# A change to a kernel

A Trainium2 kernel in raw Bass. Each change is traced through the code before it is run; then its result is given, and at the end why.

## The inputs

From the reference program:

~~~python
D_MODEL = 2048
BATCH = 1
SEQ = 512
DEPTH = 1
CHUNK = 64
N_BRANCH = 4
BRANCH_W = D_MODEL // 4
GMLP_BLOCK = 128
GMLP_GROUPS = 4
GMLP_GW = BRANCH_W // GMLP_GROUPS
HEAD_DIM = 64
N_Q_HEADS = BRANCH_W // HEAD_DIM
N_KV_HEADS = 2
Q_PER_KV = N_Q_HEADS // N_KV_HEADS
WINDOW = 128
WIN_CHUNKS = WINDOW // CHUNK
POOL_WINDOWS = (2, 4, 8, 16)
POOL_GROUPS = 4
POOL_GW = BRANCH_W // POOL_GROUPS
POOL_OUT_GW = D_MODEL // POOL_GROUPS
CONV_W = 31
D_FF = -(-8 * D_MODEL // (3 * 256)) * 256
IN_A = 2 * BRANCH_W
IN_B_Q = N_Q_HEADS * HEAD_DIM
IN_B_KV = N_KV_HEADS * HEAD_DIM
IN_B = IN_B_Q + 2 * IN_B_KV
IN_C = BRANCH_W
IN_D = 2 * BRANCH_W
D_IN = IN_A + IN_B + IN_C + IN_D
NEG = float(np.finfo(np.float32).min)
kernel_name = "hybrid_gated_parallel_mixers_chunk_causal"
_drawn_inputs = setup_inputs
def setup_inputs(seed: int = 0) -> dict:
    key = jax.random.key(seed)
    ks = jax.random.split(key, 32)
    L, D = DEPTH, D_MODEL
    def nrm(k, shape, scale):
        return jax.random.normal(k, shape, jnp.float32) * scale
    def gain(k, shape):
        return 1.0 + nrm(k, shape, 0.05)
    return {
        "x": nrm(ks[0], (BATCH, SEQ, D), 1.0),
        "norm_mix_pre": gain(ks[1], (L, D)),
        "norm_mix_post": gain(ks[2], (L, D)),
        "norm_ffn_pre": gain(ks[3], (L, D)),
        "norm_ffn_post": gain(ks[4], (L, D)),
        "w_in": nrm(ks[5], (L, D, D_IN), D ** -0.5),
        "a_vnorm_g": gain(ks[6], (L, BRANCH_W)),
        "a_vnorm_b": nrm(ks[7], (L, BRANCH_W), 0.02),
        "a_w_s": nrm(ks[8], (L, GMLP_GROUPS, GMLP_BLOCK, GMLP_BLOCK), GMLP_BLOCK ** -0.5),
        "a_b_s": gain(ks[9], (L, GMLP_GROUPS, GMLP_BLOCK)),
        "a_w_out": nrm(ks[10], (L, BRANCH_W, D), BRANCH_W ** -0.5),
        "b_sinks": nrm(ks[11], (L, N_Q_HEADS), 0.5),
        "b_w_out": nrm(ks[12], (L, BRANCH_W, D), BRANCH_W ** -0.5),
        "c_w_map": nrm(ks[13], (L, POOL_GROUPS, POOL_GW, POOL_OUT_GW), POOL_GW ** -0.5),
        "c_scale": gain(ks[14], (L, D)),
        "d_w_dw": nrm(ks[15], (L, CONV_W, BRANCH_W), CONV_W ** -0.5),
        "d_b_dw": nrm(ks[16], (L, BRANCH_W), 0.02),
        "d_ln_g": gain(ks[17], (L, BRANCH_W)),
        "d_ln_b": nrm(ks[18], (L, BRANCH_W), 0.02),
        "d_w_out": nrm(ks[19], (L, BRANCH_W, D), BRANCH_W ** -0.5),
        "w_gate": nrm(ks[20], (L, N_BRANCH, D, D), D ** -0.5),
        "b_gate": nrm(ks[21], (L, N_BRANCH, D), 0.02),
        "w_o": nrm(ks[22], (L, D, D), D ** -0.5),
        "w_ffn_in": nrm(ks[23], (L, D, 2 * D_FF), D ** -0.5),
        "w_ffn_out": nrm(ks[24], (L, D_FF, D), D_FF ** -0.5),
    }
def setup_inputs(seed=0):
    import zlib
    import numpy as np
    out = dict(_drawn_inputs(seed))
    spreads = {}
    factors = {'a_vnorm_g': 3.343,
     'a_vnorm_b': 8.0,
     'a_b_s': 3.03,
     'b_sinks': 8.0,
     'd_b_dw': 3.766,
     'd_ln_g': 2.732,
     'd_ln_b': 8.0,
     'b_gate': 8.0}
    for name, (base, spread) in spreads.items():
        noise = np.random.default_rng([zlib.crc32(name.encode()), seed]).standard_normal(out[name].shape)
        drawn = base * np.exp(spread * noise) if base else spread * noise
        out[name] = __import__('jax').numpy.asarray(drawn.astype(out[name].dtype))
    for name, factor in factors.items():
        out[name] = (out[name] * factor).astype(out[name].dtype)
    return out
~~~

## The kernel

This version passes the check below. Parts that the changes do not touch are left out, as marked.

~~~python
from contextlib import ExitStack
import numpy as np
import concourse.bass as bass
from concourse import mybir
F32 = mybir.dt.float32
F16 = mybir.dt.float16
I32 = mybir.dt.int32
ALU = mybir.AluOpType
ACT = mybir.ActivationFunctionType
AX = mybir.AxisListType
P = 128
D = 2048
S = 512
HS = S // 2
KT = D // P
KP = KT // 2
BW = 512
BT = BW // P
NB = S // P
# ... lines 20 to 28 left out
DVE_ADDS = ((6, 10, 2, 0), (7, 12, 4, 0))
POOL_ADDS = ((0, 0, 4, 1), (1, 4, 4, 1), (3, 12, 4, 1), (5, 4, 4, 0))
PE_ADDS = ((2, 8, 2, 1), (2, 10, 2, 1), (4, 0, 2, 0), (4, 2, 2, 0), (6, 8, 2, 0))
# ... lines 32 to 34 left out
FFN_BANK = (0, 2, 4, 0)
GATE_BANK = (0, 0, 2, 0)
WSCALE = 256.0
UNSCALE = 1.0 / WSCALE
UW = KP * P
STAGES, RING = 8, 4
SU = 7
N_IN = 13
# ... lines 43 to 56 stand in the diff
U_FS = U_F + 4 * (PLAIN_FFN - 1)
# ... lines 58 to 67 stand in the diff
    for w in widths:
        FREED.append(len(UNIT_AT) + 1)
        UNIT_AT.append(len(FREED) - 1)
        UNIT_W.append(w)
        UNIT_SUMS.append(0)
def strassen_units(cs, width=UW, order=range(7)):
    u, q = len(UNIT_AT), len(FREED)
    UNIT_AT.extend([(q, q + 2, q + 2, q, q + 1, q + 3, q + 3)[i] for i in order])
    UNIT_SUMS.extend([(0, 0, 4 * cs + 2, 4 * cs + 3, 4 * cs + 1, 0, 4 * cs + 4)[i] for i in order])
    UNIT_W.extend((width,) * SU)
# ... lines 78 to 88 stand in the diff
for c in range(PLAIN_O, PAIRS):
    if c >= PAIRS - 4:
        plain_units((UW,))
    assert len(UNIT_AT) == O_UNIT[c]
    strassen_units(CS_O + c - PLAIN_O)
assert len(UNIT_AT) == U_F
for _ in range(PLAIN_FFN - 1):
# ... lines 96 to 111 left out
DONE = [None] * U_END
FIRST_FFN = [(E_UNIT + [U_F + i for i in range(4)])[n] for n in (0, 4, 1, 5, 2, 3, 6, 7)]
for n, u in enumerate([u for u in range(U_F) if u not in E_UNIT] + FIRST_FFN + list(range(U_F + 4, U_END))):
    DONE[u] = n + 1
RING_UNITS = [u for u in range(U_END) if u not in E_UNIT]
WSLOT, WPREV = {u: n % RING for n, u in enumerate(RING_UNITS)}, dict(zip(RING_UNITS[RING:], RING_UNITS))
V_PRE, V_POST, V_FPRE, V_FPOST, V_CS = 0, KT, 2 * KT, 3 * KT, 4 * KT
V_BG = 5 * KT
V_DW = V_BG + 4 * KT
V_DB = V_DW + CONV_W * BT
V_LG = V_DB + BT
V_LB = V_LG + BT
NV = V_LB + BT
R_VG, R_VB, R_BS, R_SK = 0, BW, 2 * BW, 3 * BW
# ... lines 126 to 132 stand in the diff
    def up(self):
        self.n += 1
        return self.n
# ... lines 136 to 139 left out
def block_program(nc, x, w_in, w_gate, w_branch, w_c, w_o, w_ffn_in, w_ffn_out, vecs_d, rows_d, ws_d,
                  out, x2_spill, t_spill, y_spill):
    with ExitStack() as ctx:
# ... lines 143 to 147 left out
        b2 = BT * S
        stage = sb("stage", [P, STAGES, UW], F32)
        wq = sb("wq", [P, RING, 2, UW], F16)
        region_t = sb("region_t", [P, K2], F32)
        region_f = sb("region_f", [P, K2 + K2 + K2 // 2 + K2], F32)
        work = sb("work", [P, 2304], F32)
        vecs = sb("vecs", [P, NV], F32)
# ... lines 155 to 169 left out
        def view(region, start, n, dt, pattern=None, **sizes):
            v = region[:, start:start + n]
            if dt != F32:
                v = v.bitcast(dt)
            return v.rearrange(pattern, **sizes) if pattern else v
        H, O, E, X = 0, K2, 2 * K2, 2 * K2 + K2 // 2
# ... lines 176 to 192 left out
        sig1_0 = view(region_f, E_UP, S, F32)
        acc = view(region_f, E + 6 * S, 2 * S, F32, "p (t s) -> p t s", t=2)
        t_m = [view(region_f, i, 2 * S, F32, "p (q s) -> p q s", q=4) for i in (E, E + 2 * S, E + 4 * S)]
        wq_e = view(region_f, E, K2 // 2, F16, "p (u l n) -> p u l n", u=4, l=2)
        x_in = view(region_f, X, K2, F32, "p (k s) -> p k s", k=KT)
        conv = view(region_f, X, b2, F32, "p (k s) -> p k s", k=BT)
        c_x = conv
# ... lines 200 to 206 stand in the diff
        h2 = merged
        f = view(region_f, 0, FP * 3 * HS, F16, "p (i q l s) -> p i q l s", i=FP, q=3, l=2)
        FREE = FP * 3 * HS
        f_pair = [view(region_f, FREE + j * 5 * HS, 5 * HS, F32, "p (q s) -> p q s", q=5) for j in range(2)]
        f_sums = view(region_f, FREE + 10 * HS, 4 * HS, F16, "p (q l s) -> p q l s", q=4, l=2)
        f_sums_words = view(region_f, FREE + 10 * HS, 4 * HS, F32, "p (q s) -> p q s", q=4)
# ... lines 213 to 217 left out
        tset = view(region_t, 0, K2, F16, "p (q i l s) -> p q i l s", q=4, i=KP, l=2)
# ... lines 219 to 244 left out
        x_landed = [sem(f"x_landed{i}") for i in range(PAIRS)]
# ... lines 246 to 255 left out
        hi_ready, lo_ready, sums_made, unit_done = sem("hi_ready"), sem("lo_ready"), sem("sums_made"), sem("unit_done")
        copied, c_read, sig_ready, sig_used = sem("copied"), sem("c_read"), sem("sig_ready"), sem("sig_used")
        t_made, t_hi, t_lo, v_made = sem("t_made"), sem("t_hi"), sem("t_lo"), sem("v_made")
        evicted0, evicted1 = sem("evicted0"), sem("evicted1")
        x_squared, sq_ready, sq_used = sem("x_squared"), sem("sq_ready"), sem("sq_used")
        sum_ready, rms_ready, rinv_ready = sem("sum_ready"), sem("rms_ready"), sem("rinv_ready")
        irms_ready, rinv_copied = sem("irms_ready"), sem("rinv_copied")
        h_hi, h_lo, rinv_scaled = sem("h_hi"), sem("h_lo"), sem("rinv_scaled")
# ... lines 264 to 273 left out
        pv_done, b_hi, b_lo = sem("pv_done"), sem("b_hi"), sem("b_lo")
        qk_lo, vt_lo, pt_lo = sem("qk_lo"), sem("vt_lo"), sem("pt_lo")
        av_done, av_used, lnvar_ready, lnstd_ready, vn_ready, sv_done, au_ready, a_hi, a_lo = (
            sem(n) for n in ("av_done", "av_used", "lnvar_ready", "lnstd_ready", "vn_ready",
                             "sv_done", "au_ready", "a_hi", "a_lo"))
# ... lines 279 to 290 left out
        act_step, dve_step, pool_step = sem("act_step"), sem("dve_step"), sem("pool_step")
        last_squares = [[src[:, t * HS:t * HS + HS] for t in (1, 0)] for src in (rinv_sb, o_square)]
        def part(tiles, first, n, half):
# ... lines 294 to 299 stand in the diff
        @block.sync
        def _(sp):
            def load(q, src, width=UW):
                if PREV[q] is not None:
                    sp.wait_ge(lo_ready, FREED[PREV[q]])
                sp.dma_start(stage[:, SLOT[q], 0:width], src).then_inc(landed[SLOT[q]], 16)
            sp.dma_start(vecs[:, :], vecs_d).then_inc(vecs_landed, 16)
            for i in range(PAIRS):
                sp.dma_start(x_in[:, 2 * i:2 * i + 2, :], x[:, 2 * i:2 * i + 2, :]).then_inc(x_landed[i], 16)
# ... lines 309 to 311 left out
                load(q, w_in[q])
            sp.dma_start(rows, rows_d.partition_broadcast(P)).then_inc(rows_landed, 16)
# ... lines 314 to 324 stand in the diff
                        load(q + 4, w_branch[jj, j if j < 3 else 0])
                    q += 5
            for c in range(PAIRS):
                if c == PLAIN_O:
                    sp.wait_ge(unit_done, U_O)
                    for r in range(2):
# ... lines 331 to 353 left out
            def bring_sums(p, q):
                first = PIECE_AT[p]
# ... lines 356 to 393 left out
            def bring_x2(r, u):
                sp.wait_ge(x2_spilled, 128)
                sp.wait_ge(unit_done, DONE[u])
                some = slice(8 * (r % 2), 8 * (r % 2) + 8)
# ... lines 398 to 437 left out
        def _(pool):
# ... lines 439 to 501 left out
            for i, first, n, half in POOL_ADDS:
                pool.wait_ge(y_scaled, i + 1)
                some = x2_part(first, n, half)
                nc.gpsimd.tensor_tensor(some, some, part(ffn, first, n, half), ALU.add).then_inc(y_pool, 1)
        @block.scalar
        def _(act):
# ... lines 508 to 571 left out
            def exp_part(m):
                act.wait_ge(s_shift, m + 1)
                if m:
                    nc.scalar.activation(prob, prob, ACT.Exp).then_inc(exp_ready, 2)
                else:
                    act.wait_ge(consts_ready, 2)
                    own, next_ = prob[:, :, 0:CHUNK], prob[:, :, CHUNK:2 * CHUNK]
                    nc.scalar.activation(own, own, ACT.Exp).then_inc(exp_ready, 1)
                    nc.scalar.activation(next_, next_, ACT.Exp, bias=no_first).then_inc(exp_ready, 1)
                nc.scalar.activation(smax[:, 1, :], smax[:, 1, :], ACT.Exp).then_inc(exp_ready, 1)
            def evict_prob_t(m):
                act.wait_ge(pt_done, m + 1)
                if m >= 1:
                    act.wait_ge(pv_done, m)
                nc.scalar.activation(prob_t[:, :, 0, :], prob_t_banks, ACT.Copy).then_inc(pt_ready, 1)
            def heads_high(m):
                act.wait_ge(pv_done, m + 1)
                nc.scalar.activation(b_out[:, :, 0, m * P:m * P + P],
                                     psum[:, 6, :].rearrange("p (k q) -> p k q", k=4), ACT.Copy).then_inc(b_hi, 1)
            def attention_highs(k):
                if k in HEADS_AT:
# ... lines 593 to 605 stand in the diff
                    nc.scalar.activation(squares, conv[:, :, :], ACT.Square).then_inc(csq_ready, 1)
                if k in (20, 21):
                    act.wait_ge(cnorm_ready, 1)
                    for i in range(2 * (k - 20), 2 * (k - 20) + 2):
                        nc.scalar.activation(conv[:, i, :], conv[:, i, :], ACT.Silu,
                                             scale=vecs[:, V_LG + i:V_LG + i + 1],
                                             bias=vecs[:, V_LB + i:V_LB + i + 1]).then_inc(silu_ready, 1)
                if k == 21:
                    act.wait_ge(silu_ready, BT)
                    nc.scalar.activation(d_out[:, :, 0, :], conv[:, :, :], ACT.Copy).then_inc(d_hi, 1)
                if k == 24:
                    act.wait_ge(lnvar_ready, NB)
# ... lines 618 to 625 stand in the diff
            def finish(n, t):
                if C_B + 2 < n < C_C or n < C_B + 3 and (n >= C_B or t):
                    act.wait_ge(evicted1 if t else evicted0, n + 1)
# ... lines 629 to 632 left out
                elif n < C_B + 3:
                    i = 2 * (n - C_B) + t
                    if i <= BT:
                        dst = query[:, i, 0, :] if i < BT else key[:, 0, :]
                        nc.scalar.activation(dst, squares[:, i % BT, :], ACT.Copy).then_inc(qk_hi, 1)
                elif n < C_C:
# ... lines 639 to 644 stand in the diff
                attention_highs(2 * n)
                if 2 <= n < N_IN - 1:
# ... lines 647 to 685 stand in the diff
                for t in range(2):
                    nc.scalar.activation(merged[:, :, t, jj, 0, :], acc[:, t, :].rearrange("p (h s) -> p h s", h=2),
                                         ACT.Copy).then_inc(m_hi, 1)
            def keep_product(u, cs, i):
                act.wait_ge(unit_done, DONE[u])
                if cs >= 1:
# ... lines 692 to 699 stand in the diff
                keep_product(u + 2, cs, 0)
                if j == 0:
                    merged_high(jj - 1)
# ... lines 703 to 708 left out
                nc.scalar.activation(cb[:, 1, :], cb[:, 1, :], ACT.Sigmoid, bias=vecs[:, col + 1:col + 2]).then_inc(sig_ready, 1)
                hi(u + 10)
# ... lines 711 to 718 stand in the diff
                nc.scalar.activation(tset[:, :, i, 0, :], t_m[i % 3], ACT.Copy).then_inc(t_hi, 1)
            act.wait_ge(unit_done, DONE[U_O - 4])
# ... lines 721 to 723 left out
            def norm_tile(u, dst, gain, j, sums):
                t = j % 2
                act.wait_ge(unit_done, DONE[u])
                if t == 0 and sums > 0:
                    act.wait_ge(osq_used, 2 * sums)
                nc.scalar.activation(squares[:, t, :], psum[:, t, :], ACT.Square, scale=UNSCALE).then_inc(osq_ready, 1)
                nc.scalar.activation(dst[:, j, :], psum[:, t, :], ACT.Copy,
                                     scale=vecs[:, gain + j:gain + j + 1]).then_inc(evicted1 if t else evicted0, 1)
# ... lines 732 to 755 left out
            def mixed(c, cs, t):
# ... lines 757 to 760 left out
                nc.scalar.activation(mix[:, j, :], cb[:, t, :], ACT.Copy,
                                     scale=vecs[:, V_POST + j:V_POST + j + 1]).then_inc(evicted1 if t else evicted0, 1)
# ... lines 763 to 875 left out
            def y_tile(c, t):
# ... lines 877 to 880 left out
                nc.scalar.activation(ffn[:, j, :] if c == PAIRS - 1 else cb[:, t, :], cb[:, t, :], ACT.Copy,
                                     scale=vecs[:, V_FPOST + j:V_FPOST + j + 1]).then_inc(y_kept, 1)
# ... lines 883 to 906 left out
            def last_tile(t, half):
                some = slice(half * HS, half * HS + HS)
# ... lines 909 to 911 left out
                nc.scalar.activation(ffn[:, j, some], cb[:, t, some], ACT.Copy,
                                     scale=vecs[:, V_FPOST + j:V_FPOST + j + 1]).then_inc(y_kept, 1)
            def last_root(half):
                act.wait_ge(osum_ready, 3 - half)
                some = slice(2 * half, 2 * half + 2)
# ... lines 917 to 943 left out
        def _(dve):
# ... lines 945 to 964 left out
            def make_s3(u, cs):
                a, c, d, b = quarters(u)
                for q in (UNIT_AT[u], UNIT_AT[u] + 1):
                    dve.wait_ge(landed[SLOT[q]], LANDS[q])
                V.tensor_tensor(c, a, c, ALU.subtract).then_inc(sums_made, 1)
            def make_s2(u, cs):
                a, c, d, b = quarters(u)
                dve.wait_ge(lo_ready, u + 2)
                dve.wait_ge(sums_made, 4 * cs + 1)
                V.tensor_tensor(d, d, c, ALU.subtract).then_inc(sums_made, 1)
            def make_s1(u, cs):
                a, c, d, b = quarters(u)
                dve.wait_ge(sums_made, 4 * cs + 2)
                V.tensor_tensor(a, a, d, ALU.add).then_inc(sums_made, 1)
            def make_s4(u, cs):
                a, c, d, b = quarters(u)
                dve.wait_ge(lo_ready, u + 6)
                V.tensor_tensor(b, b, d, ALU.subtract).then_inc(sums_made, 1)
            def c22_c21(u, cs):
                dve.wait_ge(unit_done, DONE[u + 3])
                dve.wait_ge(copied, 3 * cs + 3)
                V.tensor_tensor(cb[:, 1, 0:HS], psum[:, Q3, 0:HS], copies[:, 2, :], ALU.add).then_inc(c_read, 1)
                V.tensor_tensor(cb[:, 1, HS:S], psum[:, Q2, 0:HS], copies[:, 2, :], ALU.add).then_inc(c_read, 1)
            def c12_c11(u, cs):
# ... lines 989 to 1002 stand in the diff
            def inverse_root(value, meanwhile=None):
                dve.wait_ge(rms_ready, value)
# ... lines 1005 to 1009 left out
            for v0, v1 in ((V_POST, V_FPRE), (V_FPOST, V_BG)):
                V.tensor_scalar(vecs[:, v0:v1], vecs[:, v0:v1], UNSCALE, None, ALU.mult).then_inc(cs_ready, 1)
# ... lines 1012 to 1170 left out
            def tasks(k):
                if 2 <= k <= 14:
                    first = 19 * (k // 2 - 1) + (7 if k % 2 else 0)
# ... lines 1174 to 1208 left out
                if k == 25:
# ... lines 1210 to 1217 left out
                    V.tensor_tensor(a_vn[:, :, :], a_vn[:, :, :],
                                    rows[:, R_VB:R_VB + BW].unsqueeze(1).to_broadcast([P, NB, BW]), ALU.add).then_inc(vn_ready, 1)
                if k == 27:
                    dve.wait_ge(sv_done, 1)
                    for g in range(BT):
                        bs = rows[:, R_BS + g * P:R_BS + g * P + P].unsqueeze(1).to_broadcast([P, NB, P])
                        V.tensor_tensor(a_vn[:, g, :].rearrange("p (m i) -> p m i", m=NB),
                                        psum[:, 2 + g, :].rearrange("p (m i) -> p m i", m=NB), bs, ALU.add).then_inc(dve_step, 1)
                        dve.wait_ge(dve_step, step.up())
                        V.tensor_tensor(a_u[:, g, :], a_u[:, g, :], a_vn[:, g, :], ALU.mult).then_inc(au_ready, 1)
# ... lines 1228 to 1241 stand in the diff
                tasks(2 * n)
# ... lines 1243 to 1248 stand in the diff
                    lo_chunk(n + 1)
                evict(n, 0)
# ... lines 1251 to 1258 stand in the diff
                dve.wait_ge(unit_done, DONE[y_unit])
                if j == 0 and jj >= 1:
                    dve.wait_ge(m_lo, 2 * jj)
                for t in range(2):
                    c = V_CS + 2 * jj + t
                    scale = vecs[:, c:c + 1] if BRANCHES[j] == 2 else UNSCALE
                    V.scalar_tensor_tensor(out=sigs[t] if j else acc[:, t, :], in0=psum[:, Y_BANK + t, :], scalar=scale,
# ... lines 1266 to 1278 left out
            def merged_low(jj):
                dve.wait_ge(merged_ready, jj + 1)
                for t in range(2):
# ... lines 1282 to 1328 stand in the diff
                dve.wait_ge(gate_open, BT + 2 * j + 2)
                merge(0, j, B + 4, (sig0_0, sig1_0))
            def m_sums(i):
                t = t_m[i % 3]
                dve.wait_ge(m_lo, 2 * i + 2)
                if i >= 3:
                    dve.wait_ge(t_lo, KP + i - 2)
                V.tensor_tensor(t.rearrange("p (h r) s -> p h r s", h=2), merged[:, :, :, i, 0, :], merged[:, :, :, i, 1, :],
                                ALU.add).then_inc(dve_step, 1)
                dve.wait_ge(dve_step, step.up())
                sum_halves(t)
            def m_t_low(i):
                t_low(i, t_m[i % 3], KP + i + 1)
            def scale_gate(t, made):
# ... lines 1343 to 1350 stand in the diff
                if j == 0:
                    merged_low(jj - 1)
                lo(u + 6)
                if following:
                    make_s3(*following)
                lo(u + 7)
# ... lines 1357 to 1362 stand in the diff
                    make_s2(*following)
                c12_c11(u, cs)
                scale_gate(0, 3 * cs + 3)
                if following:
                    make_s1(*following)
                lo(u + 10)
                if j == 1 and 3 <= jj < 6:
                    m_sums(jj - 3)
# ... lines 1371 to 1378 stand in the diff
            m_sums(3)
            m_t_low(1)
            m_sums(4)
            m_t_low(2)
            lo(U_O + 4)
# ... lines 1384 to 1467 left out
            def evict_ffn(c):
                bank = FFN_BANK[c]
# ... lines 1470 to 1496 left out
            def f_sum_321(i):
                t = f_pair[i % 2]
                dve.wait_ge(f_lo, i + 1)
                V.tensor_tensor(t[:, 2, :], t[:, 1, :], t[:, 2, :], ALU.subtract).then_inc(dve_step, 1)
                dve.wait_ge(dve_step, step.up())
                V.tensor_tensor(t[:, 0:2, :], t[:, 3, :].unsqueeze(1).to_broadcast([P, 2, HS]), t[:, 1:3, :],
                                ALU.subtract).then_inc(fs_made, 1)
            def f_sum_4(i):
                t = f_pair[i % 2]
                dve.wait_ge(fs_made, 2 * i + 1)
                V.tensor_tensor(t[:, 3, :], t[:, 4, :], t[:, 1, :], ALU.subtract).then_inc(fs_made, 1)
            def f_sums_low(i):
# ... lines 1509 to 1515 stand in the diff
            u = U_F + 4
            lo(u)
# ... lines 1518 to 1675 left out
            def last_root(half):
                dve.wait_ge(rms_ready, 5 - half)
                some = slice(2 * half, 2 * half + 2)
                V.reciprocal(irms[:, 3, some], rms[:, 3, some]).then_inc(irms_ready, 1)
            def scale_y(i):
                half, first = 1 - i // 4, 4 * (i % 4)
# ... lines 1682 to 1692 left out
            def add_x2(i):
                step_, first, n, half = DVE_ADDS[i]
# ... lines 1695 to 1709 left out
        def _(pe):
# ... lines 1711 to 1723 left out
            def plain_tile(u, t, src, slots, bank=0):
                for r in range(2):
                    pe.wait_ge(lo_ready, u + r + 1)
                    for i in range(KP):
                        k = 2 * i + r
                        xk = tile_set(src, k)
                        last = three(bank + t, slots[:, WSLOT[u + r]], i * P, xk[:, :, 0, :], xk[:, :, 1, :], k == 0, k == KT - 1)
                    last.then_inc(unit_done, 1)
# ... lines 1732 to 1757 left out
            def gather_others(half):
                some = slice(2 * half, 2 * half + 2)
# ... lines 1760 to 1792 left out
            def second_chunk():
                def some(u, t, tiles):
# ... lines 1795 to 1868 left out
            def tasks(k):
                if k == 17:
                    pe.wait_ge(conv_added, 1)
                    pe.wait_ge(vt_lo, 1)
                    mm(psum[:, 7, :], ones[:, :], squares[:, 0, :], start=True, stop=True).then_inc(mean_done, 1)
                if k == 15:
                    pe.wait_ge(qk_lo, BT + 1)
                    pe.wait_ge(evicted1, C_B + 3)
                    pe.wait_ge(rinv_scaled, 1)
                    for m in range(NB):
                        nc.tensor.transpose(psum[:, 6, m * P:m * P + P], val[:, m * P:m * P + P], ident[:, :])
                    for m in range(NB - 1):
                        last = nc.tensor.transpose(psum[:, 7, m * P:m * P + P], val[:, m * P + CHUNK:m * P + CHUNK + P],
                                                   ident[:, :])
                    last.then_inc(vt_done, 1)
                if k == 19:
                    pe.wait_ge(csq_added, 1)
                    mm(psum[:, 7, :], ones[:, :], squares[:, 0, :], start=True, stop=True).then_inc(var_done, 1)
                if k in HEADS_AT:
                    heads(HEADS_AT.index(k))
                if k in SCORES_AT:
                    scores(SCORES_AT.index(k))
                if k in PROBS_AT:
                    prob_transposes(PROBS_AT.index(k))
                if 0 <= k - 20 < NB:
                    m = k - 20
                    if m == 0:
                        pe.wait_ge(gelu_ready, BT)
                        pe.wait_ge(cstd_ready, 1)
                    else:
                        pe.wait_ge(av_used, m)
                    for i in range(BT):
                        last = nc.tensor.transpose(psum[:, 7, i * P:i * P + P], a_v[:, i, m * P:m * P + P], ident[:, :])
                    last.then_inc(av_done, 1)
                if k == 27:
                    pe.wait_ge(vn_ready, 1)
                    pe.wait_ge(wst_masked, 1)
                    pe.wait_ge(pt_lo, NB)
                    for g in range(BT):
                        for m in range(NB):
                            last = mm(psum[:, 2 + g, m * P:m * P + P], a_vn[:, m, g * P:g * P + P], wst[:, g, :], start=True, stop=True)
                    last.then_inc(sv_done, 1)
            def branch(u, j, g):
                b = BRANCHES[j]
                src, kts = ((a_out, BT), (b_out, BT), (c_out, 1), (d_out, BT))[b]
                for t in range(2):
                    for k in range(kts):
                        x_hi, x_lo = (src[:, g if b == 2 else k, l, :] for l in range(2))
                        last = three(Y_BANK + t, wq[:, WSLOT[u]], (2 * k + t) * P, x_hi, x_lo, k == 0, k == kts - 1)
                last.then_inc(unit_done, 1)
# ... lines 1919 to 1922 left out
            def strassen(s, u, cs, first=False, units=0, chunks=0, turn=None):
                pe.wait_ge(lo_ready, at(u + 1, units, turn))
                if not first:
                    pe.wait_ge(copied, at(3 * cs, 3 * chunks, turn))
                product(u, Q1, lambda i: s[:, 1, 0, i], True)
                pe.wait_ge(lo_ready, at(u + 2, units, turn))
                if not first:
                    pe.wait_ge(c_read, at(3 * cs - 1, 3 * chunks, turn))
                product(u + 1, Q2, lambda i: tset[:, 3, i], True)
                pe.wait_ge(lo_ready, at(u + 3, units, turn))
                pe.wait_ge(copied, at(3 * cs + 1, 3 * chunks, turn))
                product(u + 2, Q1, lambda i: tset[:, 1, i], False)
                pe.wait_ge(lo_ready, at(u + 4, units, turn))
                if not first:
                    pe.wait_ge(c_read, at(3 * cs, 3 * chunks, turn))
                product(u + 3, Q3, lambda i: tset[:, 2, i], True)
                pe.wait_ge(lo_ready, at(u + 5, units, turn))
                pe.wait_ge(copied, at(3 * cs + 2, 3 * chunks, turn))
                product(u + 4, Q1, lambda i: tset[:, 0, i], False)
                pe.wait_ge(lo_ready, at(u + 6, units, turn))
                product(u + 5, Q4, lambda i: s[:, 1, 1, i], True)
                pe.wait_ge(lo_ready, at(u + 7, units, turn))
                pe.wait_ge(c_read, at(3 * cs + 1, 3 * chunks, turn))
                product(u + 6, Q3, lambda i: s[:, 0, 1, i], False)
# ... lines 1947 to 1953 left out
            for n in range(2, N_IN):
                slots = wq_t if n % 2 else wq
                pe.wait_ge(evicted0, n if n > 2 else 1)
                plain_tile(4 * n, 0, h, slots)
                tasks(2 * n + 1)
                pe.wait_ge(evicted1, n if n > 2 else 1)
# ... lines 1960 to 1973 stand in the diff
                    pe.wait_ge(d_lo, 1)
                    pe.wait_ge(b_lo, NB)
                    pe.wait_ge(av_used, NB)
# ... lines 1977 to 1994 stand in the diff
                if c == 0:
                    first_o_tile()
                else:
                    plain_tile(u, 0, merged, wq)
                pe.wait_ge(evicted1, E_O + c)
                plain_tile(u + 2, 1, merged, wq)
            pe.wait_ge(t_lo, 2 * KP)
# ... lines 2002 to 2089 left out
            def bring_x2(i):
                step_, first, n, half = PE_ADDS[i]
# ... lines 2092 to 2094 left out
            def add_y(i):
                step_, first, n, half = PE_ADDS[i]
# ... lines 2097 to 2119 left out
STRASSEN_ORDER = [0, 2, 3, 1]
def kernel(**inputs):
# ... lines 2122 to 2128 left out
    order += [o_b + heads, cols(o_b + BW, o_c), cols(BW, 2 * BW), cols(0, BW), cols(o_c, o_d)]
    order = np.concatenate(order)
# ... lines 2131 to 2136 stand in the diff
    w_c = a["c_w_map"][0].reshape(BT, P, 2, 2 * P).transpose(0, 2, 1, 3).reshape(PAIRS, P, 2 * P)
    w_o = _halves(a["w_o"][0])
    w_o[PLAIN_O:] = w_o[PLAIN_O:, STRASSEN_ORDER]
    w_o = w_o.reshape(-1, P, UW)
    gu = np.concatenate([np.r_[j * P:j * P + P, DFF + j * P:DFF + j * P + P] for j in range(FT)])
    up = a["w_ffn_in"][0][:, gu]
# ... lines 2143 to 2149 left out
    def by_tile(v):
        return v.reshape(-1, P).T
    vecs = np.concatenate([by_tile(a[n][0]) for n in (
# ... lines 2153 to 2171 left out
~~~

## The check

Each version is built for the chip and then run in the instruction-level simulator with its race detector on. The run must end, and the outputs must be finite and agree with the reference within bounds. A version can fail by a data race, a semaphore race, a deadlock, NaN or inf, wrong values, a read of memory that it has not written, or a refusal by the build. The simulator fills memory that was never written with NaN and refuses most reads of bytes that still belong to an earlier tile.

## Change 1, to the kernel above

~~~diff
--- before.py
+++ after.py
@@ -43,14 +43,13 @@
 PAIRS = KT // 2
 C_D, C_B, C_AV, C_AU, C_C = 0, 4, 7, 9, 11
 BRANCHES = (3, 1, 0, 2)
-PLAIN_O, PLAIN_FFN = 2, 4
+PLAIN_G, PLAIN_O, PLAIN_FFN = 2, 2, 4
 PIECES = (8, 7, 7)
 PIECE_AT = (0, 8, 15)
 NX = len(PIECES) * PAIRS
 U_G0 = 4 * N_IN
-U_G = U_G0 + 4 * 5
-GU = 4 * (SU + 1)
-U_O = U_G + (PAIRS - 1) * GU
+U_G = U_G0 + PLAIN_G * 5
+U_O = U_G + (4 * PAIRS - PLAIN_G) * (SU + 1)
 O_UNIT = [U_O + 4 * c if c < PLAIN_O else U_O + 4 * PLAIN_O + SU * (c - PLAIN_O) + max(0, c - PAIRS + 5) for c in range(PAIRS)]
 E_UNIT = [O_UNIT[c] - 1 for c in range(PAIRS - 4, PAIRS)]
 U_F = O_UNIT[PAIRS - 1] + SU
@@ -58,10 +57,10 @@
 U_X = U_FS + SU * (FT - PLAIN_FFN)
 U_END = U_X + SU * NX
 Q_X = 4 * N_IN + 20 * PAIRS + 4 * PAIRS + 4 * FT
-CS_G, CS_O = 0, 4 * (PAIRS - 1)
+CS_G, CS_O = 0, 4 * PAIRS - PLAIN_G
 CS_F = CS_O + PAIRS - PLAIN_O
 CS_X = CS_F + FT - PLAIN_FFN
-E_G, E_O = N_IN, N_IN + 4
+E_G, E_O = N_IN, N_IN + PLAIN_G
 E_F = E_O + PAIRS
 UNIT_AT, UNIT_W, UNIT_SUMS, FREED = [], [], [], []
 def plain_units(widths):
@@ -78,11 +77,16 @@
     FREED.extend((u + 4, u + 5, u + 7, u + 7))
 for _ in range(N_IN):
     plain_units((UW,) * 4)
-for b in BRANCHES:
-    plain_units((UW,) * 4 + ((2 * P,) if b == 2 else (UW,)))
-for jj in range(1, PAIRS):
+def gate_at(jj, j):
+    n = 4 * jj + j - PLAIN_G
+    return U_G + (SU + 1) * n, CS_G + n
+for jj in range(PAIRS):
     for j, b in enumerate(BRANCHES):
-        strassen_units(CS_G + 4 * (jj - 1) + j)
+        if jj == 0 and j < PLAIN_G:
+            plain_units((UW,) * 4)
+        else:
+            assert len(UNIT_AT) == gate_at(jj, j)[0]
+            strassen_units(gate_at(jj, j)[1])
         plain_units((2 * P,) if b == 2 else (UW,))
 for _ in range(PLAIN_O):
     plain_units((UW,) * 4)
@@ -126,7 +130,7 @@
 NR = 3 * BW + 8
 HALF0, HALF1 = slice(0, 64), slice(64, 128)
 SQ_SLOT = (0, 1, 2, 3, 1, 2, 3, 1)
-SCORES_AT, NORMALIZE_AT, PROBS_AT, HEADS_AT = (15, 17, 20, 23), (15, 18, 21, 24), (16, 19, 22, 25), (17, 20, 23, 26)
+SCORES_AT, NORMALIZE_AT, PROBS_AT, HEADS_AT = (15, 17, 20, 22), (15, 18, 20, 22), (16, 19, 21, 23), (17, 20, 22, 24)
 class Count:
     def __init__(self):
         self.n = 0
@@ -200,7 +204,8 @@
         tap_sum = view(region_f, X + b2, S, F32)
         prob_t = view(region_f, X + b2, b2 // 2, F16, "p (g l q) -> p g l q", g=2, l=2)
         sig0_0 = view(region_f, X + b2 + HS, S, F32)
-        t_h = view(region_f, O + 2 * b2, 4 * S, F32, "p (u q s) -> p u q s", u=2, q=4)
+        t_h = [view(region_f, i, 2 * S, F32, "p (q s) -> p q s", q=4)
+               for i in (X + 6 * S, O, O + 2 * S, O + 8 * S, O + 10 * S, X + 6 * S, O + 8 * S, O + 10 * S)]
         a_vn = view(region_f, X + 2 * b2, b2, F32, "p (m c) -> p m c", m=NB)
         a_u = view(region_f, X + 3 * b2, b2, F32, "p (k s) -> p k s", k=BT)
         merged = view(region_f, X, K2, F16, SET, **set_sizes)
@@ -294,6 +299,10 @@
             return tiles[:, first:first + n, half * HS:half * HS + HS]
         def x2_part(first, n, half):
             return x2b[:, half, first:first + n, :]
+        def by_half(t):
+            return t.rearrange("p (h r) s -> p h r s", h=2)
+        def by_tile(t):
+            return t.rearrange("p (r h) s -> p h r s", r=2)
         def tile_set(s, k):
             return s[:, :, k % 2, k // 2, :, :]
         block = ctx.enter_context(nc.Block())
@@ -314,11 +323,34 @@
             sp.dma_start(wst, ws_d).then_inc(ws_landed, 16)
             for q in range(8, 4 * N_IN):
                 load(q, w_in[q])
+            def bring_pair(i):
+                sp.dma_start(t_h[i].rearrange("p (r h) s -> p r (h s)", r=2), x[:, 2 * i:2 * i + 2, :]).then_inc(x_landed[i], 16)
+            def bring_pairs(q):
+                if q == 4 * N_IN + 7:
+                    sp.wait_ge(av_done, NB)
+                    bring_pair(1)
+                    bring_pair(2)
+                    sp.wait_ge(pv_done, NB)
+                    bring_pair(3)
+                    bring_pair(4)
+                if q == 4 * N_IN + 9:
+                    sp.wait_ge(t_lo, 1)
+                    bring_pair(5)
+                if q == 4 * N_IN + 14:
+                    sp.wait_ge(t_lo, 4)
+                    bring_pair(6)
+                if q == 4 * N_IN + 15:
+                    sp.wait_ge(t_lo, 5)
+                    bring_pair(7)
+            sp.wait_ge(h_lo, KT)
+            sp.wait_ge(x_squared, PAIRS)
+            bring_pair(0)
             q = 4 * N_IN
             for jj in range(PAIRS):
                 for j, b in enumerate(BRANCHES):
                     for i in range(4):
                         load(q + i, w_gate[jj, j, i])
+                        bring_pairs(q + i)
                     if b == 2:
                         load(q + 4, w_c[jj], 2 * P)
                     else:
@@ -593,13 +625,15 @@
                     heads_high(HEADS_AT.index(k))
                 if k in PROBS_AT:
                     evict_prob_t(PROBS_AT.index(k))
+                if k in SCORES_AT and k % 2 == 0:
+                    exp_part(SCORES_AT.index(k))
             def tasks(k):
                 if k == 15:
                     act.wait_ge(vt_done, 1)
                     nc.scalar.activation(val_tok[:, 0, 0:2 * NB - 1, :], val_banks, ACT.Copy).then_inc(vt_ready, 1)
                 if k == 19:
                     mean_root(psum[:, 7, :], BW, LN_EPS, var_done, 1, cstd_ready)
-                if k in SCORES_AT:
+                if k in SCORES_AT and k % 2:
                     exp_part(SCORES_AT.index(k))
                 if k == 18:
                     act.wait_ge(centered, 1)
@@ -618,8 +652,9 @@
                     nc.scalar.activation(lnrs[:, :], lnmv[:, :, 1], ACT.Sqrt, bias=LN_EPS).then_inc(lnstd_ready, 1)
                 if k == 28:
                     act.wait_ge(au_ready, BT)
+                    act.wait_ge(t_lo, 3)
                     nc.scalar.activation(a_out[:, :, 0, :], a_u[:, :, :], ACT.Copy).then_inc(a_hi, 1)
-                if k == 32:
+                if k == 30:
                     act.wait_ge(win_used, BT)
                     act.wait_ge(t_lo, KP)
                     nc.scalar.activation(c_out[:, :, 0, :], c_x[:, :, :], ACT.Copy).then_inc(c_hi, 1)
@@ -639,6 +674,14 @@
                     dst, i = (a_v, n - C_AV) if n < C_AU else (a_u, n - C_AU)
                     tile = dst[:, 2 * i + t, :]
                     nc.scalar.activation(tile, tile, ACT.Gelu).then_inc(gelu_ready, 1)
+            def pair_scaled(i):
+                act.wait_ge(x_landed[i], 32)
+                for k in (2 * i, 2 * i + 1):
+                    some = t_h[i][:, 2 * (k % 2):2 * (k % 2) + 2, :]
+                    nc.scalar.activation(some, some, ACT.Copy, scale=vecs[:, V_PRE + k:V_PRE + k + 1]).then_inc(v_made, 1)
+            def t_high(i):
+                act.wait_ge(t_made, i + 1)
+                nc.scalar.activation(by_half(tset[:, :, i, 0, :]), by_tile(t_h[i]), ACT.Copy).then_inc(t_hi, 1)
             hi_chunk(2)
             finish(0, 1)
             for n in range(1, N_IN):
@@ -647,39 +690,55 @@
                     hi_chunk(n + 1)
                 tasks(2 * n)
                 finish(n, 0)
-                if n + 1 == N_IN:
+                if n == N_IN - 1:
+                    act.wait_ge(unit_done, DONE[4 * (N_IN - 2) + 3])
+                    t_high(0)
                     hi(U_G0)
                     hi(U_G0 + 1)
                 attention_highs(2 * n + 1)
                 tasks(2 * n + 1)
+                if n == N_IN - 2:
+                    pair_scaled(0)
+                    pair_scaled(1)
+                if n == N_IN - 1:
+                    pair_scaled(2)
+                    t_high(1)
+                    pair_scaled(3)
                 finish(n, 1)
             hi(U_G0 + 2)
+            t_high(2)
             hi(U_G0 + 3)
-            def t_high(i):
-                act.wait_ge(t_made, i + 1)
-                nc.scalar.activation(tset[:, :, i, 0, :], t_h[:, i % 2], ACT.Copy).then_inc(t_hi, 1)
             def first_gate(j):
                 b, u, k = BRANCHES[j], U_G0 + 5 * j, 2 * (N_IN + j)
-                attention_highs(k)
                 tasks(k)
                 hi(u + 4)
                 col = V_BG + b * KT
+                if j == 0:
+                    pair_scaled(4)
+                    t_high(3)
                 hi(u + 5)
-                if j < 3:
-                    t_high(3 * j)
+                if j == 0:
+                    pair_scaled(5)
+                if j == 1:
+                    t_high(6)
                 act.wait_ge(evicted0, E_G + j + 1)
                 nc.scalar.activation(sig0_0, sig0_0, ACT.Sigmoid, bias=vecs[:, col:col + 1]).then_inc(gate_open, 1)
-                if j < 3:
-                    t_high(3 * j + 1)
                 tasks(k + 1)
+                if j == 0:
+                    t_high(4)
                 hi(u + 6)
+                if j == 0:
+                    pair_scaled(6)
                 hi(u + 7)
-                if j < 2:
-                    t_high(3 * j + 2)
+                if j == 0:
+                    t_high(5)
+                    pair_scaled(7)
+                if j == 1:
+                    t_high(7)
                 act.wait_ge(evicted1, E_G + j + 1)
                 nc.scalar.activation(sig1_0, sig1_0, ACT.Sigmoid, bias=vecs[:, col + 1:col + 2]).then_inc(gate_open, 1)
                 hi(u + 8)
-            for j in range(4):
+            for j in range(PLAIN_G):
                 first_gate(j)
             def merged_high(jj):
                 act.wait_ge(merged_ready, jj + 1)
@@ -692,8 +751,10 @@
                     act.wait_ge(c_read, 3 * (cs - 1) + (3, 3, 2)[i])
                 nc.scalar.activation(copies[:, i, :], psum[:, Q1, 0:HS], ACT.Copy).then_inc(copied, 1)
             def gate(jj, j):
-                b, u, cs = BRANCHES[j], U_G + GU * (jj - 1) + (SU + 1) * j, CS_G + 4 * (jj - 1) + j
+                b, (u, cs) = BRANCHES[j], gate_at(jj, j)
                 col = V_BG + b * KT + 2 * jj
+                if jj == 0:
+                    tasks(2 * (N_IN + j))
                 keep_product(u, cs, 1)
                 hi(u + 4)
                 hi(u + 5)
@@ -711,8 +772,8 @@
                 act.wait_ge(gate_scaled, 2 * cs + 2)
                 nc.scalar.activation(cb[:, 0, :], cb[:, 0, :], ACT.Sigmoid, bias=vecs[:, col:col + 1]).then_inc(sig_ready, 1)
                 hi(u + 11)
-            for jj in range(1, PAIRS):
-                for j in range(4):
+            for jj in range(PAIRS):
+                for j in range(0 if jj else PLAIN_G, 4):
                     gate(jj, j)
             def t_high_merged(i):
                 act.wait_ge(t_made, KP + i + 1)
@@ -989,14 +1050,15 @@
                 dve.wait_ge(unit_done, DONE[u + 6])
                 V.tensor_tensor(cb[:, 0, :].rearrange("p (h s) -> p h s", h=2), psum[:, Q3:Q4 + 1, 0:HS],
                                 copies[:, 0:2, :], ALU.add).then_inc(c_read, 1)
-            def sum_halves(t):
-                V.tensor_tensor(t[:, 2, :], t[:, 0, :], t[:, 2, :], ALU.subtract).then_inc(dve_step, 1)
+            def sum_halves(t, quarters_at=(0, 1, 2, 3)):
+                t0, t1, t2, t3 = (t[:, q, :] for q in quarters_at)
+                V.tensor_tensor(t2, t0, t2, ALU.subtract).then_inc(dve_step, 1)
                 dve.wait_ge(dve_step, step.up())
-                V.tensor_tensor(t[:, 0, :], t[:, 1, :], t[:, 0, :], ALU.subtract).then_inc(dve_step, 1)
+                V.tensor_tensor(t0, t1, t0, ALU.subtract).then_inc(dve_step, 1)
                 dve.wait_ge(dve_step, step.up())
-                V.tensor_tensor(t[:, 1, :], t[:, 1, :], t[:, 2, :], ALU.subtract).then_inc(dve_step, 1)
+                V.tensor_tensor(t1, t1, t2, ALU.subtract).then_inc(dve_step, 1)
                 dve.wait_ge(dve_step, step.up())
-                V.tensor_tensor(t[:, 3, :], t[:, 3, :], t[:, 1, :], ALU.subtract).then_inc(t_made, 1)
+                V.tensor_tensor(t3, t3, t1, ALU.subtract).then_inc(t_made, 1)
             def t_low(i, t, done):
                 dve.wait_ge(t_hi, done)
                 V.tensor_tensor(tset[:, :, i, 1, :], t, tset[:, :, i, 0, :], ALU.subtract).then_inc(t_lo, 1)
@@ -1228,14 +1290,21 @@
                 if k == 29:
                     dve.wait_ge(a_hi, 1)
                     V.tensor_tensor(a_out[:, :, 1, :], a_u[:, :, :], a_out[:, :, 0, :], ALU.subtract).then_inc(a_lo, 1)
-                if k in (27, 31):
+                if k in (27, 29):
                     for g, w in list(enumerate(POOL_WINDOWS))[0 if k == 27 else 2:2 if k == 27 else 4]:
                         dve.wait_ge(win_ready, g + 1)
                         V.scalar_tensor_tensor(out=c_x[:, g, :], in0=squares[:, 2 * (g % 2), :], scalar=1.0 / w,
                                                in1=c_x[:, g, :], op0=ALU.mult, op1=ALU.subtract).then_inc(win_used, 1)
-                if k == 33:
+                if k == 31:
                     dve.wait_ge(c_hi, 1)
                     V.tensor_tensor(c_out[:, :, 1, :], c_x[:, :, :], c_out[:, :, 0, :], ALU.subtract).then_inc(c_lo, 1)
+            def h_sums(i):
+                dve.wait_ge(v_made, 2 * i + 2)
+                sum_halves(t_h[i], (0, 2, 1, 3))
+            def h_t_low(i):
+                dve.wait_ge(t_hi, i + 1)
+                V.tensor_tensor(by_half(tset[:, :, i, 1, :]), by_tile(t_h[i]), by_half(tset[:, :, i, 0, :]),
+                                ALU.subtract).then_inc(t_lo, 1)
             for n in range(1, N_IN):
                 if n == 1:
                     lo_chunk(2)
@@ -1243,6 +1312,8 @@
                 if n > C_B and 2 * (n - C_B) - 1 < BT:
                     query_low(2 * (n - C_B) - 1)
                 if n == N_IN - 1:
+                    h_sums(1)
+                    h_t_low(0)
                     lo(U_G0)
                     lo(U_G0 + 1)
                 elif n >= 2:
@@ -1251,8 +1322,15 @@
                 tasks(2 * n + 1)
                 if n >= C_B and 2 * (n - C_B) <= BT:
                     query_low(2 * (n - C_B))
+                if n == N_IN - 2:
+                    h_sums(0)
+                if n == N_IN - 1:
+                    h_sums(2)
+                    h_t_low(1)
                 evict(n, 1)
             lo(U_G0 + 2)
+            h_sums(3)
+            h_t_low(2)
             lo(U_G0 + 3)
             def merge(jj, j, y_unit, sigs):
                 i = 2 * (4 * jj + j)
@@ -1282,47 +1360,37 @@
                     dve.wait_ge(m_hi, 2 * jj + t + 1)
                     V.tensor_tensor(merged[:, :, t, jj, 1, :], acc[:, t, :].rearrange("p (h s) -> p h s", h=2),
                                     merged[:, :, t, jj, 0, :], ALU.subtract).then_inc(m_lo, 1)
-            def h_sums(i):
-                t = t_h[:, i % 2]
-                if i == 0:
-                    dve.wait_ge(b_lo, NB)
-                    dve.wait_ge(h_lo, KT)
-                elif i >= 2:
-                    dve.wait_ge(t_lo, i - 1)
-                V.tensor_tensor(t.rearrange("p (h r) s -> p h r s", h=2), h[:, :, :, i, 0, :], h[:, :, :, i, 1, :],
-                                ALU.add).then_inc(dve_step, 1)
-                dve.wait_ge(dve_step, step.up())
-                sum_halves(t)
-            def h_t_low(i):
-                t_low(i, t_h[:, i % 2], i + 1)
-            for j in range(4):
+            for j in range(PLAIN_G):
                 B, k = U_G0 + 5 * j, 2 * (N_IN + j)
                 tasks(k)
                 lo(B + 4)
-                if j < 3:
-                    h_sums(3 * j)
-                else:
-                    make_s3(U_G, 0)
+                if j == 0:
+                    h_sums(4)
+                    h_t_low(3)
+                if j == 1:
+                    h_sums(6)
+                    h_t_low(5)
+                if j == PLAIN_G - 1:
+                    make_s3(U_G, CS_G)
                 lo(B + 5)
-                if j < 3:
-                    h_sums(3 * j + 1)
-                    h_t_low(3 * j)
                 dve.wait_ge(unit_done, DONE[B + 1])
                 if j:
                     dve.wait_ge(sig_used, adds.now())
                 scale_out(GATE_BANK[j], sig0_0, evicted0)
                 tasks(k + 1)
                 lo(B + 6)
-                if j < 2:
-                    h_sums(3 * j + 2)
-                if j < 3:
-                    h_t_low(3 * j + 1)
-                else:
-                    make_s2(U_G, 0)
-                    make_s1(U_G, 0)
+                if j == 0:
+                    h_t_low(4)
+                    h_sums(5)
+                if j == 1:
+                    h_sums(7)
+                    h_t_low(6)
+                if j == PLAIN_G - 1:
+                    make_s2(U_G, CS_G)
+                    make_s1(U_G, CS_G)
                 lo(B + 7)
-                if j < 2:
-                    h_t_low(3 * j + 2)
+                if j == 1:
+                    h_t_low(7)
                 dve.wait_ge(unit_done, DONE[B + 3])
                 scale_out(GATE_BANK[j] + 1, sig1_0, evicted1)
                 lo(B + 8)
@@ -1343,8 +1411,10 @@
                 dve.wait_ge(c_read, made)
                 V.tensor_tensor(cb[:, t, :], cb[:, t, :], rinv_sb[:, :], ALU.mult).then_inc(gate_scaled, 1)
             def gate(jj, j):
-                u, cs = U_G + GU * (jj - 1) + (SU + 1) * j, CS_G + 4 * (jj - 1) + j
+                u, cs = gate_at(jj, j)
                 following = (u + SU + 1, cs + 1) if cs + 1 < CS_O else None
+                if jj == 0:
+                    tasks(2 * (N_IN + j))
                 lo(u + 4)
                 lo(u + 5)
                 make_s4(u, cs)
@@ -1357,6 +1427,8 @@
                 dve.wait_ge(sig_used, adds.now())
                 c22_c21(u, cs)
                 scale_gate(1, 3 * cs + 2)
+                if jj == 0:
+                    tasks(2 * (N_IN + j) + 1)
                 lo(u + 8)
                 lo(u + 9)
                 if following:
@@ -1371,8 +1443,8 @@
                 lo(u + 11)
                 dve.wait_ge(sig_ready, 2 * cs + 2)
                 merge(jj, j, u + SU, (cb[:, 0, :], cb[:, 1, :]))
-            for jj in range(1, PAIRS):
-                for j in range(4):
+            for jj in range(PAIRS):
+                for j in range(0 if jj else PLAIN_G, 4):
                     gate(jj, j)
             merged_low(PAIRS - 1)
             m_t_low(0)
@@ -1509,7 +1581,7 @@
                 dve.wait_ge(fs_hi, i + 1)
                 V.tensor_tensor(f_sums[:, :, 1, :], f_pair[i % 2][:, 0:4, :], f_sums[:, :, 0, :], ALU.subtract).then_inc(fs_lo, 1)
             def x_sums(i):
-                dve.wait_ge(v_made, 2 * i + 2)
+                dve.wait_ge(v_made, KT + 2 * i + 2)
                 sum_halves(t_ffn[:, i % 2])
             def x_low(i):
                 t_low(i, t_ffn[:, i % 2], 2 * KP + i + 1)
@@ -1960,14 +2032,22 @@
                 plain_tile(4 * n + 2, 1, h, slots)
                 tasks(2 * n + 2)
             for j in range(4):
-                u, n = U_G0 + 5 * j, N_IN + j
-                pe.wait_ge(evicted0, E_G + (0, 1, 0, 2)[j])
-                plain_tile(u, 0, h, wq, bank=GATE_BANK[j])
-                tasks(2 * n + 1)
-                pe.wait_ge(evicted1, E_G + (0, 1, 0, 2)[j])
-                plain_tile(u + 2, 1, h, wq, bank=GATE_BANK[j])
-                tasks(2 * n + 2)
-                pe.wait_ge(lo_ready, u + 5)
+                n = N_IN + j
+                if j < PLAIN_G:
+                    u = U_G0 + 5 * j
+                    pe.wait_ge(evicted0, E_G + (0, 1, 0)[j])
+                    plain_tile(u, 0, h, wq, bank=GATE_BANK[j])
+                    tasks(2 * n + 1)
+                    pe.wait_ge(evicted1, E_G + (0, 1, 0)[j])
+                    plain_tile(u + 2, 1, h, wq, bank=GATE_BANK[j])
+                    tasks(2 * n + 2)
+                    u += 4
+                else:
+                    u, cs = gate_at(0, j)
+                    pe.wait_ge(t_lo, KP)
+                    strassen(h, u, cs, cs == 0)
+                    u += SU
+                pe.wait_ge(lo_ready, u + 1)
                 if j == 1:
                     pe.wait_ge(au_ready, BT)
                 if j == 0:
@@ -1977,18 +2057,14 @@
                 else:
                     pe.wait_ge((b_lo, a_lo, c_lo)[j - 1], (NB, 1, 1)[j - 1])
                     pe.wait_ge(y_used, 2 * j)
-                branch(u + 4, j, 0)
-            def pair_stage(jj, first=False):
+                branch(u, j, 0)
+            for jj in range(1, PAIRS):
                 for j in range(4):
-                    u, cs = U_G + GU * (jj - 1) + (SU + 1) * j, CS_G + 4 * (jj - 1) + j
-                    strassen(h, u, cs, first and j == 0)
+                    u, cs = gate_at(jj, j)
+                    strassen(h, u, cs)
                     pe.wait_ge(lo_ready, u + SU + 1)
                     pe.wait_ge(y_used, 2 * (4 * jj + j))
                     branch(u + SU, j, jj // 2)
-            pe.wait_ge(t_lo, KP)
-            pair_stage(1, first=True)
-            for jj in range(2, PAIRS):
-                pair_stage(jj)
             for c in range(PLAIN_O):
                 u = U_O + 4 * c
                 pe.wait_ge(evicted0, E_O + c)
@@ -2131,6 +2207,7 @@
     proj = a["w_in"][0]
     w_in = np.concatenate([_by_k(proj[:, order[:2 * P]]), _halves(proj[:, order[2 * P:]])]).reshape(-1, P, UW)
     w_gate = np.stack([_halves(a["w_gate"][0, b]) for b in BRANCHES], axis=1)
+    w_gate[0, PLAIN_G:] = w_gate[0, PLAIN_G:][:, STRASSEN_ORDER]
     w_gate[1:] = w_gate[1:, :, STRASSEN_ORDER]
     w_branch = np.stack([a[n][0][r].reshape(BT, P, PAIRS, 2 * P).transpose(2, 1, 0, 3).reshape(PAIRS, P, UW)
                          for n, r in (("d_w_out", cols(BW)), ("b_w_out", heads), ("a_w_out", cols(BW)))], axis=1)
~~~

### Trace

**Step 1. The hunks in order.**
- Constants: `PLAIN_G = 2`. `U_G`, `U_O`, `CS_O` and `E_O` move.
- Unit tables: `gate_at` replaces the `GU` arithmetic. Gates (0,2) and (0,3) become seven-product units.
- `SCORES_AT`, `NORMALIZE_AT`, `PROBS_AT` and `HEADS_AT` move earlier.
- `t_h` becomes eight views of 2·S words, at X+6S, O, O+2S, O+8S and O+10S, with three reuses.
- `by_half` and `by_tile` are new views.
- SP: `bring_pair` and `bring_pairs` reload `x` into `t_h` and raise `x_landed[i]` a second time.
- ACT: even score steps move to `attention_highs`, `a_out` gains a `t_lo` wait, `c_out` moves to k=30, `pair_scaled` is new, and `t_high` is re-placed.
- ACT gates: `first_gate` runs twice and `gate` starts inside jj=0.
- DVE: `sum_halves` gets a quarter order; `h_sums` and `h_t_low` are re-placed; `x_sums` waits for `KT` more.
- PE: gates (0,2) and (0,3) call `strassen`.
- Host: `w_gate[0, 2:]` is reordered.

**Step 2. Unit numbering.** With `N_IN = 13`, `U_G0 = 52` and `U_G = 52+10 = 62`. `gate_at(0,2)` = (62, 0), `gate_at(0,3)` = (70, 1), `gate_at(1,0)` = (78, 2), and the last, (7,3), has n=29: (294, 29). Its branch unit is 301, and `U_O = 62+30*8 = 302`. `CS_O = 30`. The new assert holds: two plain gates append 10 units after 52, giving 62. The stage pieces per gate stay four plus one, so `Q_X` needs no change. Numbering closes.

**Step 3. Host order.** `w_gate[0, PLAIN_G:]` selects two branches of four pieces, and `[:, STRASSEN_ORDER]` permutes the pieces. The shape is kept, and it covers exactly the gates that now call `strassen`.

**Step 4. Sizes of the pair buffers.** `x[:, 2i:2i+2, :]` is 2·512 = 1024 words per partition. `t_h[i]` is 4·256 = 1024 words. The destination `"p (r h) s -> p r (h s)"` is [128, 2, 512], with the partition in dim 0. Both sides are F32, so a copy issued from SP needs no cast. The operand is legal.

**Step 5. Reused slots.** Pair 5 shares X+6S with pair 0 and waits for `t_lo` 1. Pair 6 shares O+8S with pair 3 and waits for `t_lo` 4. Pair 7 shares O+10S with pair 4 and waits for `t_lo` 5. `t_lo` rises once per pair, in DVE order, after the last read of that pair, so those thresholds are the right ones. Whether another unseen view occupies X+6S..X+8S when pair 0 arrives depends on lines left out.

**Step 6. tset against wq_t.** Odd chunks use `wq_t`, the last being n=11. Could `t_high(0)` overwrite weights still in use? ACT first executes `act.wait_ge(unit_done, DONE[4 * (N_IN - 2) + 3])`, which is unit 47, the last of chunk 11. That line closes it.

**Step 7. Early pairs, for progress.** At n=11 ACT runs `pair_scaled(0)` and `pair_scaled(1)`. Pair 1 is brought at q=59, after `load(59)` and `av_done` 4. `load(59)` reuses the slot of piece 51 and needs `FREED[51] = 52`, which the lows of chunk 12 supply during n=11. PE issues the fourth `av_done` in `tasks(23)`, and the fourth `pv_done` in `tasks(24)`, since `HEADS_AT[3] = 24`. PE needs only `evicted1` 11 between them, from chunk 10. DVE's `h_sums(0)` needs only pair 0. No cycle appears in the printed lines.

Then at n=12: `h_sums(1)` makes `t_made` 2, `t_high(0)` makes `t_hi` 1, `h_t_low(0)` makes `t_lo` 1, `pair_scaled(2)` makes `v_made` 6, and `t_high(1)` and `pair_scaled(3)` follow. After the loop, `t_high(2)` waits for `t_made` 3, made by `h_sums(2)`. These advance.

**Step 8. When is each pair brought?** The calls are inside the inner loop:

`for i in range(4): load(q + i, ...); bring_pairs(q + i)`

The fifth piece uses `load(q + 4, ...)` with no call after it, followed by `q += 5`. By hand for jj=0, with q as offset from 52:
- j=0: calls with 0, 1, 2, 3; offset 4 is the branch load.
- j=1: calls with 5, 6, 7, 8; offset 9 is the branch load.
- j=2: calls with 10, 11, 12, 13; offset 14 is the branch load.
- j=3: calls with 15, 16, 17, 18; offset 19 is the branch load.
- jj=1 starts at 20, and later values only grow.

The tests are equalities: `4 * N_IN + 7`, `+ 9`, `+ 14` and `+ 15`. Offset 7 is called and brings pairs 1 to 4. Offset 15 is called and brings pair 7. Offsets 9 and 14 are exactly the omitted ones. Does another line bring pairs 5 and 6? The only call outside `bring_pairs` is `bring_pair(0)`. Both branches of `if b == 2` are printed or in the diff, and neither calls it. Pairs 5 and 6 are never reloaded.

**Step 9. The consumer of pair 5.** `x_landed[5]` rises by 16 at the initial `x_in` load and stays at 16. In `first_gate(0)`, after `hi(u + 5)`, ACT runs `pair_scaled(5)`, whose first line is `act.wait_ge(x_landed[i], 32)`. No other printed increment reaches `x_landed[5]`. ACT stops there, before gate 0's first Sigmoid.

DVE then runs `scale_out` for tile 0, `tasks(27)`, `lo(B+6)`; unit 58's high comes after the stuck wait, so DVE stops as well. PE stops for `lo_ready`. SP stops when its ring of eight stages is full. No timing avoids this.

**Step 10. Could SP be stuck earlier, or offset 15 fire wrongly?** SP's loads from 60 on wait for `lo_ready` of units eight pieces back, and it reaches 67 only when unit 59 (piece 59) is lowered, which never happens. Pair 7 is therefore not brought either; the root remains pair 5.

**Step 11. Remaining places.** `a_out` at k=28 waits for `t_lo` 3, and `c_out` at k=30 for `t_lo` `KP`; with the stall neither later value is reached. `x_sums` waiting for `KT + 2i + 2` agrees with 16 `pair_scaled` increments. `sum_halves(t_h[i], (0, 2, 1, 3))` pairs with `by_tile`: output quarters 1 and 2 swap on both the sum and the store, so they agree. The banks used by the moved attention steps are in lines left out, so no collision is claimed.

**Step 12. Weighing.** The missing calls at offsets 9 and 14 are certain on every schedule and leave ACT waiting for `x_landed[5]` at 32. A buffer overlap at X+6S, or a bank clash among the moved attention steps, is only possible and rests on unseen lines. The forecast is a hang early in gate 0.

Verdict before the run: it deadlocks (chance of passing: 3 in 100).

### Result

The version deadlocked.

~~~text
DeadlockException: Deadlock detected!
simulate(): machine quiescent with 55 timeline(s) still parked — deadlock:
  core 0 I-12277: parked on SemWait { wait: SyncWait { sync_type: semaphore, id: 150, ant_name: Some("lo_ready"), wait_mode: sem_ge_imm, wait_value: Some(59), wait_reg: None }, receive_overhead_ns: 29 }
  core 0 I-1229
~~~

## Trying a fix

Steps 8 and 9 found it. ACT parks at `x_landed[5]` 32, before `hi(u + 6)`, unit 58, so `lo_ready` stays at 58. The printed wait for 59 fits PE's unit 58 or SP's `load(66)`; the cut message names no engine. Offsets 9 and 14 need their call.

~~~diff
--- before.py
+++ after.py
@@ -356,4 +356,5 @@
                     else:
                         load(q + 4, w_branch[jj, j if j < 3 else 0])
+                    bring_pairs(q + 4)
                     q += 5
             for c in range(PAIRS):
~~~

Offset 9 now brings pair 5 after `t_lo` 1, already made in chunk 12. Offset 14 needs `lo_ready` 59 and `t_lo` 4, both of which precede the need for pair 6; offset 15 needs 60 and `t_lo` 5. No cycle follows in the printed order. The late pairs, `c_out` and the first seven-product gates run for the first time, so an overlap on unseen lines could still appear, but is less likely than a pass. Chance of passing: 80 in 100.

The patched version passed the check.

The run confirms that the two missing fetches were the fault: the kernel finishes with correct values in the simulator; the patched version was not run on a chip. The patch cures the fault. It moves pairs 5 and 6 at the two intended points and gives up no part of the change. The printed code shows no other trigger at an offset that is never passed. The cut message does not show ACT's wait on `x_landed[5]`; that link comes from the printed code, and the patched run bears it out.

## Why change 1 failed

The rule comes from the code: a wait for 32 needs a second increment of 16 that some instruction issues, and an equality test fires only if the call is made with that value. Before the change the pair sums did not depend on a second fetch: DVE made them in `h_sums` from `h`, already in SBUF. By that code a chip would hang too (not run).

The trace in hindsight. The forecast was right, with the right cause. Step 8 decided it by listing the offsets that are called, and step 9 followed the missing increment to ACT and DVE.

Step 7 is false in "PE needs only `evicted1` 11 between them": `plain_tile(46, 1, ...)` also waits for `lo_ready` 47 and 48.

Step 11 is false in "neither later value is reached": `h_t_low(0)` to `h_t_low(3)` precede the stall, so `t_lo` reaches 4. Only `KP`, 8, is missed.

Steps 5 and 11 left the overlap at X+6S and the PSUM banks to left-out lines. The patched version keeps both layouts and passed the check, which settles them for the simulator only.

To carry over. When a transfer is triggered by an equality test on a loop counter, list the values with which the test is actually called, including pieces handled outside the inner loop, and match each trigger to the semaphore wait that needs it.
